# A change to a kernel

A Trainium2 kernel in raw Bass. Each change is traced through the code before it is run; then its result is given, and at the end why.

## The inputs

From the reference program:

~~~python
D_MODEL = 1024
BATCH = 1
SEQ = 1024
DEPTH = 1
DEC_BATCH = 8
DEC_SEQ = 1
PAST_LEN = 2048
PAGE_SIZE = 128
HEAD_DIM = 64
A_HEADS = 8
KV_HEADS = 2
GROUP = A_HEADS // KV_HEADS
CMP_STRIDE = 16
CMP_LEN = 2 * CMP_STRIDE
SEL_BLOCK = 64
N_SELECT = 16
WINDOW = 512
Q_BLOCK = 128
ATTN_SCALE = HEAD_DIM ** -0.5
B_HEADS = 8
B_DK = 128
B_DV = 64
HGRN_CHUNK = 32
D_FF = 4 * D_MODEL
DEEPNORM_ALPHA = (2.0 * DEPTH) ** 0.25
DEEPNORM_BETA = (8.0 * DEPTH) ** -0.25
LN_EPS = 1e-5
NEG = -1e30
FORCE = 1e6
Q_A = A_HEADS * HEAD_DIM
KV_A = 2 * KV_HEADS * HEAD_DIM
GATE_A = 3 * A_HEADS
Q_B = B_HEADS * B_DK
F_B = B_HEADS * B_DK
I_B = B_HEADS * B_DV
G_B = B_HEADS * B_DV
MERGE = 2 * D_MODEL
SPLITS = (Q_A, KV_A, KV_A, KV_A, GATE_A, Q_B, F_B, I_B, G_B, MERGE)
D_IN = Q_A + 3 * KV_A + GATE_A + Q_B + F_B + I_B + G_B + MERGE
kernel_name = 'nsa_hgrn2_deepnorm_hybrid_step'
~~~

The reference program's inputs, by name, type and shape:

~~~text
x_prompt: float32 [1, 1024, 1024]
x_sample: float32 [8, 1, 1024]
cache_cmp_kv: float32 [1, 160, 128, 2, 2, 64]
cache_sel_kv: float32 [1, 160, 128, 2, 2, 64]
cache_win_kv: float32 [1, 8, 512, 2, 2, 64]
state_hgrn: float32 [1, 8, 8, 128, 64]
page_table: int32 [8, 16]
w_in: float32 [1, 1024, 6424]
cmp_w: float32 [1, 2, 32, 64, 64]
cmp_pos: float32 [1, 2, 32, 64]
hgrn_lb_logits: float32 [2, 1024]
hgrn_norm_g: float32 [1, 64]
w_br_a: float32 [1, 512, 1024]
w_br_b: float32 [1, 512, 1024]
w_out: float32 [1, 1024, 1024]
ln1_g: float32 [1, 1024]
ln1_b: float32 [1, 1024]
w_up: float32 [1, 1024, 4096]
w_down: float32 [1, 4096, 1024]
ln2_g: float32 [1, 1024]
ln2_b: float32 [1, 1024]
~~~

## The kernel

This version passes the check below. Parts that the changes do not touch are left out, as marked.

~~~python
from contextlib import ExitStack
import numpy as np
import concourse.bass as bass
from concourse import mybir
F32 = mybir.dt.float32
F32R = mybir.dt.float32r
BF16 = mybir.dt.bfloat16
I32 = mybir.dt.int32
U32 = mybir.dt.uint32
ALU = mybir.AluOpType
ACT = mybir.ActivationFunctionType
AX = mybir.AxisListType
P = 128
D = 1024
KD = D // P
SEQ = 1024
NQ = SEQ // P
NB = 8
T = SEQ + NB
HD = 64
# ... lines 21 to 24 left out
NCMP_P = SEQ // STRIDE
NCMP_S = PAST // STRIDE
CMP_LEN = 32
WINDOW = 512
# ... lines 29 to 32 left out
DV = 64
CH = 32
NCH = SEQ // CH
F_FF = 4096
# ... lines 37 to 40 left out
NROW = NB * 8
# ... lines 42 to 73 left out
    at, out = 0, []
# ... lines 75 to 82 left out
RANK_C, RANK_J = 8, 5
# ... lines 84 to 98 left out
    at, out = 0, []
# ... lines 100 to 116 left out
        self.eng, self.sem, self.n = eng, sem, 0
# ... lines 118 to 121 left out
def hybrid_step(nc, x_p, x_s, c_cmp, c_sel, c_win, state, table, w_in, cmp_w, cmp_pos, lb_logits, norm_g,
                w_br_a, w_br_b, w_out, ln1_g, ln1_b, w_up, w_down, ln2_g, ln2_b, consts, kpos, dbias, before_d,
                y_p, y_s_out, cmp_p, sel_p, win_p, hg_p, cmp_s, sel_s, win_s, hg_s):
    with ExitStack() as ctx:
        def sb(name, shape, dt=F32):
            return ctx.enter_context(nc.sbuf_tensor(name, shape, dt))
        def sem(name):
            return ctx.enter_context(nc.semaphore(name))
        NC_ = consts.shape[1]
        K_at = (nc.sbuf_base + 31) // 32 * 32
        K = sb("consts_sb", [P, NC_])
        def const(name, rows=P):
# ... lines 134 to 136 left out
        at, n = CONSTS["cmpmask"]
# ... lines 138 to 146 left out
        aT_at = (nc.sbuf_base + 31) // 32 * 32
        aT = sb("aT", [P, 4, T])
        WR = 4
# ... lines 150 to 152 left out
        arena_at = (nc.sbuf_base + 31) // 32 * 32
        arena = sb("arena", [P, ARENA])
        PS = ctx.enter_context(nc.psum_tensor("PS", [P, 8, 512], F32))
        xh_kept = nc.dram_tensor("x_high_kept", [P, KD * T], F32).ap().rearrange("p (k t) -> p k t", k=KD)
        vd_kept = nc.dram_tensor("v_decode_kept", [NB, HG * DV], F32).ap()
        aT_kept = nc.dram_tensor("attn_kept", [P, 4 * SEQ], F32).ap().rearrange("p (j t) -> p j t", j=4)
        def rounded(name, base, at, *dims):
            assert base + 4 * (at + int(np.prod(dims))) <= arena_at + 4 * ARENA
            return nc.alloc_sbuf_tensor_at(name, [P, *dims], F32R, offset=base + 4 * at)
        def view(at, *dims, rows=P):
            n = int(np.prod(dims))
            assert at + n <= ARENA, (at, n)
            v = arena[0:rows, at:at + n]
            names = "abcd"[:len(dims)]
            if len(dims) > 1:
                v = v.rearrange(f"p ({' '.join(names)}) -> p {' '.join(names)}",
                                **{names[i]: dims[i] for i in range(1, len(dims))})
            return v
# ... lines 171 to 190 left out
        PT = [view(o + 1024 * i, 2, 512) for i in range(3)]; o += 3 * 1024
# ... lines 192 to 305 left out
        raw = view(o, 2, 8 * 256); o += 2 * 8 * 256
# ... lines 307 to 394 left out
        at, n = CONSTS["causal"][0], NB * DV
# ... lines 396 to 479 left out
        wdn = view(o + 2 * KD * P, 2, 2, D)
        wdl = rounded("w_down_low", arena_at, o + 2 * KD * P, 2, 2, D)
        wdh = rounded("w_down_high", arena_at, o + 2 * KD * P + 4 * D, 2, D)
# ... lines 483 to 487 left out
        x1 = view(o, NQ + 1, D)
        o += (NQ + 1) * D
        lng = view(o, 2, D); o += 2 * D
        o = max(o, 12 * T + KD * D + 16 + KD * T + 4 * 512)
# ... lines 492 to 498 left out
        ud = view(o, 2, 2, NB); o += 4 * NB
        whU = rounded("w_high_up", arena_at, 2 * D, 2, KD, P)
        assert 2 * D + 2 * KD * P <= 4 * T
        LN_ORDER = [0, NQ, *range(1, NQ)]
        UP_ORDER = [(0, 0), (0, 1), (1, 0), (1, 1), (0, 2), (1, 2)]
        UP_ORDER += [(i, ci) for i in range(2, F_FF // P) for ci in range(3)]
        def up_high(i):
# ... lines 506 to 519 stand in the diff
            units += [(wv, C_MG + P * i, P, None, None), (wv, C_MG + D + P * i, P, None, None),
                      (wbr, P * i, P, None, None)]
        U_U = len(units)
        wupv = w_up[0].rearrange("(k p) c -> p k c", p=P)
        wupv = (wupv[:, 0:4], wupv[:, 4:8])
        for i in range(F_FF // P):
# ... lines 526 to 531 left out
        f_ps, f_dve, ln_v, ln_r, ln_c = (sem("mix_ready"), sem("residual_done"), sem("variance_ready"), sem("norm_steps_act"),
                                         sem("ln_steps"))
        x1_s, xt1_ps, xt1_act, x1_sc = sem("x1_ready"), sem("x1_turned"), sem("x1_copied"), sem("x1_scaled")
        x1l_dve = sem("x1_low_parts")
        wd_in, wdh_act, wdl_dve = [sem(f"w_down{i}") for i in range(2)], sem("w_down_high"), sem("w_down_low")
# ... lines 537 to 544 stand in the diff
            return ((4, 6, 2)[s] if s < 3 else 4 * (s % 2) + 2) + ab
        def gate_value(s, ab):
            return sgb0[:, s, ab, :] if s < 3 else sgb[:, s % 2, ab, 0:T // 3]
        def gate_done(s, ab):
# ... lines 549 to 551 left out
        assert [3 + wstep(HG - 1, s) % 5 for s in (6, 7, 8, 9, 10)] == [3, 4, 5, 6, 7]
        def unit_done(n):
            if n < U_M:
                return u_ps, 3 * (n + 1)
            if n < U_U:
                i, part = (n - U_M) // 3, (n - U_M) % 3
                return g_ps, (gate_done(3 * i + 2, 0), gate_done(3 * i + 2, 1), products_done(3 * i + 2))[part]
            return u_ps, 3 * U_M + up_chunks(n - U_U)
        SPLITS_M, SPLITS_O = U_M, U_M + 2 * KD
        SPLITS_U = SPLITS_O + 7
        MIXED = NQ + 1
# ... lines 563 to 567 left out
        wdhL = [rounded(f"w_down_high_last{j}", wring_at, (U_U + F_FF // P - 4 + j) % WR * KD * P, D) for j in range(2)]
        assert KD * P == D
        def down_high(g, j):
            return wdhL[j][:, :] if g == NG - 1 else wdh[:, j, :]
        block = ctx.enter_context(nc.Block())
        @block.sync
        def _(sp):
            def load_unit(n):
                v, c, m, _, _ = units[n]
                if n >= WR:
                    sp.wait_ge(*unit_done(n - WR))
# ... lines 579 to 581 left out
            sp.dma_start(K[:, 0:P], consts[:, 0:P]).then_inc(c_in, 16)
# ... lines 583 to 673 left out
            for n in range(U_M + WR + 2, U_U):
# ... lines 675 to 677 left out
            for n in range(U_U, U_U + WR):
                load_unit(n)
            sp.wait_ge(m_dve2, NM)
            sp.dma_start(lng[:, 0, :], ln1_g.to_broadcast([P, D])).then_inc(ln_in, 16)
            sp.dma_start(lng[:, 1, :], ln1_b.to_broadcast([P, D])).then_inc(ln_in, 16)
            for p, t in enumerate(LN_ORDER):
                if p >= 2:
                    sp.wait_ge(f_dve, p - 1)
                src = x_p[0, P * t:P * (t + 1), :] if t < NQ else x_s[:, 0, :]
# ... lines 687 to 706 stand in the diff
                sp.wait_ge(y_s, half + 1)
                cols = slice(512 * half, 512 * (half + 1))
                sp.dma_start(y_p[0, P * (NQ - 1):SEQ, cols], x1[:, NQ - 1, cols]).then_inc(y_out, 16)
            sp.wait_ge(y_out, 16 * (NQ + 2))
        def split_product(pe, out, wh, wlow, xh, xlow, start=True, stop=True):
            tiles = len(wh)
            for k in range(tiles):
                for i, (w, x) in enumerate(((wh[k], xh[k]), (wh[k], xlow[k]), (wlow[k], xh[k]))):
                    mm = pe.matmul(out, w, x, start=(start and k == 0 and i == 0), stop=(stop and k == tiles - 1 and i == 2))
            return mm
        def first_halves(pe):
            pe.wait_ge(xh_in, 16)
            pe.wait_ge(wl_dve, U_IB + 1)
            for ci, (c0, cn) in enumerate(CHUNKS):
                if ci == 2:
# ... lines 722 to 725 left out
        def split_high(act, n, dst):
            m = units[n][2]
            act.wait_ge(w_in_s[n % WR], 32 * (n // WR + 1))
            act.activation(dst[:, :, 0:m], wring[:, n % WR, :, 0:m], ACT.Copy).then_inc(wh_act, 1)
# ... lines 730 to 734 left out
        def unit_matmuls(pe, n):
            v, c, m, _, _ = units[n]
            pe.wait_ge(w_in_s[n % WR], 32 * (n // WR + 1))
            pe.wait_ge(wl_dve, n + 1)
            if n == U_IB + 1:
                for tiles in (range(4), range(4, KD)):
                    if tiles[0]:
                        pe.wait_ge(xh_in, 48)
                    for ci, (c0, cn) in enumerate(CHUNKS):
                        if not tiles[0]:
                            pe.wait_ge(u_act, 3 * n + ci - 2)
# ... lines 746 to 767 left out
        def _(pe):
# ... lines 769 to 1188 left out
            for h in range(HG):
# ... lines 1190 to 1209 left out
                for t in range(NQ):
                    for j in range(4):
                        rows = slice(CH * j, CH * (j + 1))
# ... lines 1213 to 1225 left out
            def merge_gate(s, ab, h=None):
                i, ci = s // 3, s % 3
# ... lines 1228 to 1231 left out
                high = whM[:, 2 * (i % 2) + ab] if i else whH[:, n % 2]
# ... lines 1233 to 1264 left out
            for s in range(NM):
                i, ci = s // 3, s % 3
# ... lines 1267 to 1297 left out
            for p, t in enumerate(LN_ORDER):
# ... lines 1299 to 1302 left out
                def split(out, k, half, start=False, stop=False):
                    cols = slice(512 * half, 512 * (half + 1))
# ... lines 1305 to 1336 left out
                mm.then_inc(f_ps, 1)
# ... lines 1338 to 1341 left out
            def up(y):
                i, ci = UP_ORDER[y]
                c0, cn = CHUNKS[ci]
                if ci == 0:
                    pe.wait_ge(wl_dve, SPLITS_U + i + 1)
                if y >= 4:
                    pe.wait_ge(relu_act, y - 3)
                split_product(pe, PS[:, (y + 2) % 4, 0:cn], [up_high(i)[:, k] for k in range(KD)],
                              [wl[:, (U_U + i) % WR, k] for k in range(KD)], [x1h[:, k, c0:c0 + cn] for k in range(KD)],
                              [xl[:, k, c0:c0 + cn] for k in range(KD)]).then_inc(u_ps, 1)
            pe.wait_ge(x1l_dve, 2 * 4)
            pe.wait_ge(f_dve, NQ)
            up(0)
            pe.wait_ge(x1l_dve, 2 * 7)
            up(1)
            pe.wait_ge(f_dve, NQ + 1)
            up(2)
            turn_x1(NQ)
            up(3)
            pe.wait_ge(x1l_dve, 2 * (NQ + 1))
            up(4)
            up(5)
            def down_decode(g):
# ... lines 1365 to 1411 stand in the diff
            for t in range(NQ + 1):
                n = toks(t)
                if t == 3 or t == 8:
                    split_high(act, t // 8, whA[:, t // 8])
                for half in range(2):
                    act.wait_ge(xt_ps, 2 * t + half + 1)
                    act.activation(xhA[:, 4 * half:4 * half + 4, P * t:P * t + n],
                                   PS[:, 4 + 2 * (t % 2) + half, :].rearrange("p (j n) -> p j n", j=4)[:, :, 0:n], ACT.Copy
                                   ).then_inc(xt_act, 1)
            def unit_copy(n):
                v, c, m, dst, fn = units[n]
                for ci, (c0, cn) in enumerate(CHUNKS):
                    act.wait_ge(u_ps, 3 * n + ci + 1)
                    act.activation(dst[0:m, c0:c0 + cn], unit_out(3 * n + ci, m, cn), fn).then_inc(u_act, 1)
            def stage_q(n, parts=range(4)):
                cols = slice(512 * (n % 2), 512 * (n % 2 + 1))
                for p in parts:
                    two = p // 2
# ... lines 1430 to 1432 left out
                    dst = q2[two][0:HD, cols] if p % 2 else q1[two][HD * two:HD * (two + 1), cols]
                    act.activation(dst, q, ACT.Copy, scale=HD ** -0.5).then_inc(q_s, 1)
# ... lines 1435 to 1437 left out
            for n in range(NU_ATT):
# ... lines 1439 to 1441 left out
                if n == 2:
                    act.wait_ge(pos_in, 4 * 16)
                    act.activation(masks[:, :], K[:, 0:masks.shape[1]], ACT.Copy).then_inc(mk_act, 1)
# ... lines 1445 to 1449 left out
                if n == 5:
                    act.wait_ge(cp_dve, 3)
                    act.activation(kc1[0:HD, :, :], cmpK[:, 0:2, :], ACT.Copy).then_inc(cp_act, 1)
# ... lines 1453 to 1467 left out
            def exp(j):
# ... lines 1469 to 1475 left out
                two = j % 2
# ... lines 1477 to 1499 left out
            for j in range(NJ):
# ... lines 1501 to 1506 left out
                for e, (r, c0, c1) in enumerate(ev):
                    ins = act.activation(PT[j % 3][0:r, 0, c0:c1], PS[0:r, 4 + first_group[j] % 2, c0:c1], ACT.Copy)
# ... lines 1509 to 1576 left out
            def step_copy(h, s):
                i = wstep(h, s)
                act.wait_ge(w_ps, i + 1)
                dst = kkt[:, 4 * s:4 * s + 4, :] if s < 2 else Ub.rearrange("p (t j) v -> p t j v", j=4)[:, :, s - 4, :]
# ... lines 1581 to 1645 left out
            for s in range(3, NM):
                if s % 3 == 1 and s // 3 + 1 < KD:
                    i = s // 3 + 1
                    for ab in range(2):
                        act.wait_ge(*unit_done(U_M + 3 * (i - 2) + ab))
                        split_high(act, U_M + 3 * i + ab, whM[:, 2 * (i % 2) + ab])
                if s == NM - 4:
                    act.wait_ge(wo_in[1], 16)
                    for k in range(4, 7):
                        act.activation(out_high(k), wo[:, k], ACT.Copy).then_inc(wh_act, 1)
# ... lines 1656 to 1658 left out
            def mix_high(p):
                act.activation(xl[mixed(p)], mT[mixed(p)], ACT.Copy).then_inc(uh_act, 1)
# ... lines 1661 to 1666 left out
            for k in range(4):
                act.activation(out_high(k), wo[:, k], ACT.Copy).then_inc(wh_act, 1)
# ... lines 1669 to 1671 left out
                n = toks(LN_ORDER[p])
                act.wait_ge(ln_v, p + 1)
                act.activation(rstd[0:n, 0:1], mv[0:n, 1:2], ACT.Sqrt, bias=epsb[0:n, :]).then_inc(ln_r, 1)
            def relu(y):
# ... lines 1676 to 1682 stand in the diff
                if p == NQ:
                    for y in range(3):
                        relu(y)
                for half in range(2):
                    act.wait_ge(xt1_ps, 2 * p + half + 1)
                    act.activation(x1h[:, 4 * half:4 * half + 4, P * t:P * t + n],
                                   PS[:, 4 + 2 * (p % 2) + half, :].rearrange("p (j n) -> p j n", j=4)[:, :, 0:n], ACT.Copy
                                   ).then_inc(xt1_act, 1)
# ... lines 1691 to 1720 stand in the diff
                at = NQ + 1 + 4 * p
                act.activation(rstd2[0:n, t, 0:1], mv2[0:n, t, 1:2], ACT.Sqrt, bias=epsb[0:n, :]).then_inc(ln_r, 1)
                if p < NQ:
                    act.activation(rstd2[0:n, t, 2:3], mv2[0:n, t, 0:1], ACT.Copy, scale=-1.0).then_inc(ln_r, 1)
                    act.wait_ge(ln_r, at + 2)
                    act.wait_ge(l2_f, p + 1)
                    act.activation(rstd2[0:n, t, 2:3], rstd2[0:n, t, 2:3], ACT.Copy, scale=rstd2[0:n, t, 1:2]).then_inc(ln_r, 1)
                    act.wait_ge(ln_r, at + 3)
                    act.activation(x1[0:n, t, :], x1[0:n, t, :], ACT.Identity, scale=rstd2[0:n, t, 1:2],
                                   bias=rstd2[0:n, t, 2:3]).then_inc(ln_r, 1)
        @block.vector
        def _(dve):
            for t in range(NQ + 1):
# ... lines 1734 to 1736 left out
                for half in range(2):
                    dve.wait_ge(xt_act, 2 * t + half + 1)
                    s = (slice(None), slice(4 * half, 4 * half + 4), slice(P * t, P * t + n))
                    dve.tensor_tensor(xl[s], PS[:, 4 + 2 * (t % 2) + half, :].rearrange("p (j n) -> p j n", j=4)[:, :, 0:n],
                                      xhA[s].bitcast(F32), ALU.subtract).then_inc(xt_dve, 1)
# ... lines 1742 to 1746 left out
            for half in range(2):
                dve.tensor_scalar(idx[:, half, :], PS[:, 7, 0:NB], 16.0, const("half")[:, half:half + 1],
                                  ALU.mult, ALU.add).then_inc(ix_s, 1)
# ... lines 1750 to 1756 left out
            for c in range(2):
                s = slice(2 * c, 2 * c + 2)
                ins = dve.scalar_tensor_tensor(
# ... lines 1760 to 1770 left out
            def kv_copy(t):
                n = toks(t)
                one, two = PS[0:n, 4 + 2 * (t % 2), :], PS[0:n, 5 + 2 * (t % 2), :]
# ... lines 1774 to 1800 left out
            def low_k_second(p):
                br, cols = p // 8, slice(256 * (p // 2 % 4), 256 * (p // 2 % 4 + 1))
# ... lines 1803 to 1809 left out
            def slope_row(n, parts=range(4)):
                cols = slice(512 * (n % 2), 512 * (n % 2 + 1))
                for p in parts:
                    two = p // 2
# ... lines 1814 to 1848 left out
            def maxima(j):
# ... lines 1850 to 1854 left out
                if wc:
                    c0 = blocks(j)[-1][3]
                    ins = dve.tensor_reduce(nm[:, 1:2], sc[:, c0:c0 + NCMP_P], AX.X, ALU.max, negate=True)
# ... lines 1858 to 1880 left out
            def second(j):
# ... lines 1882 to 1887 left out
                for e, (r, c0, c1) in enumerate(ev):
                    ins = dve.tensor_copy(PT[j % 3][0:r, 1, c0:c1], PS[0:r, 4 + (first_group[j] + 1) % 2, c0:c1])
# ... lines 1890 to 1992 left out
                ds(dve.tensor_tensor(rk2, rk2, ranking("before").rearrange("p (j b) -> p j b", j=RANK_J), ALU.mult))
# ... lines 1994 to 2147 left out
            for h in range(HG):
# ... lines 2149 to 2152 left out
                for s in (2, 3):
                    i = wstep(h, s)
                    dve.wait_ge(w_ps, i + 1)
                    for j in range(4):
                        ins = dve.copy_predicated(atm[:, 4 * (s - 2) + j, :], maskb, PS[:, 3 + i % 5, P * j:P * (j + 1)])
# ... lines 2158 to 2163 left out
                for c in range(NCH):
# ... lines 2165 to 2168 left out
                    if c == 0:
                        ins = dve.tensor_copy(Sb[:, 0, :], Ub[:, 0, :])
                    else:
                        ins = dve.scalar_tensor_tensor(out=Sb[:, c, :], in0=Sb[:, c - 1, :], scalar=dec[:, c:c + 1],
# ... lines 2173 to 2198 left out
            for j in range(4):
                ins = dve.scalar_tensor_tensor(out=rT[:, j, SEQ:T], in0=PS[:, 2, 480 + NB * j:480 + NB * (j + 1)],
# ... lines 2201 to 2211 left out
            for s in range(NM):
                i, ci = s // 3, s % 3
# ... lines 2214 to 2242 left out
            def x1_low(p):
                t = LN_ORDER[p]
                for half in range(2):
                    dve.wait_ge(xt1_act, 2 * p + half + 1)
                    at = (slice(None), slice(4 * half, 4 * half + 4), slice(P * t, P * t + toks(t)))
                    dve.tensor_tensor(xl[at], PS[:, 4 + 2 * (p % 2) + half, :].rearrange("p (j n) -> p j n", j=4)[:, :, 0:toks(t)],
                                      x1h[at].bitcast(F32), ALU.subtract).then_inc(x1l_dve, 1)
# ... lines 2250 to 2256 left out
            for p, t in enumerate(LN_ORDER):
                dve.wait_ge(f_ps, p + 1)
# ... lines 2259 to 2262 left out
                if t < NQ:
                    dve.scalar_tensor_tensor(out=x1[:, t, :], in0=xr[:, p % 2, :], scalar=ALPHA,
                                             in1=PS[:, 2 * (p % 2):2 * (p % 2) + 2, :].rearrange("p a n -> p (a n)"),
                                             op0=ALU.mult, op1=ALU.add).then_inc(f_dve, 1)
                else:
# ... lines 2268 to 2275 left out
                    dve.tensor_tensor(y, y, PS[0:NB, 2 * (p % 2) + 1, :], ALU.add).then_inc(f_dve, 1)
# ... lines 2277 to 2283 left out
                if p == 5:
                    for i in range(2):
                        split_low(dve, U_U + i, SPLITS_U + i, up_high(i))
            x1_low(NQ)
            x1_scaled(NQ)
            dve.wait_ge(x1_sc, NQ + 1)
            def add_decode(bank):
# ... lines 2291 to 2306 stand in the diff
            def half_moments(t, half):
                n = toks(t)
                lc(dve.bn_stats(stats2[0:n, t, half, :], x1[0:n, t, 512 * half:512 * (half + 1)]))
            def variance(p):
# ... lines 2311 to 2317 left out
                return dve.reciprocal(rstd2[0:n, t, 1:2], rstd2[0:n, t, 0:1])
            def add_down(d, t, half, earlier):
                dve.wait_ge(dn_ps, d + 1)
                if earlier >= 0:
# ... lines 2322 to 2357 stand in the diff
            p = 0
            for e, (t, gs) in enumerate(LAST):
# ... lines 2360 to 2366 stand in the diff
                        dve.wait_ge(dn_dve, last_sum(e, half) + 1)
                        half_moments(t, half)
                if e == 1:
                    for half in range(2):
                        y = x1[0:NB, NQ, 512 * half:512 * (half + 1)]
                        lc(dve.tensor_tensor(y, y, PS[32 * half:32 * half + NB, 4, :], ALU.add))
# ... lines 2373 to 2378 left out
                if p < NQ:
                    reciprocal(p).then_inc(l2_f, 1)
# ... lines 2381 to 2387 left out
            for half in range(2):
                y = x1[:, NQ - 1, 512 * half:512 * (half + 1)]
                dve.scalar_tensor_tensor(out=y, in0=y, scalar=rstd2[:, NQ - 1, 1:2], in1=lng[:, 1, 512 * half:512 * (half + 1)],
                                         op0=ALU.mult, op1=ALU.add).then_inc(y_s, 1)
        @block.gpsimd
        def _(pool):
            def store(t):
                rows = slice(P * t, P * (t + 1))
# ... lines 2396 to 2400 left out
                if t >= NQ // 2:
                    rows = slice(P * t - WINDOW, P * (t + 1) - WINDOW)
# ... lines 2403 to 2473 left out
            def load_state(h):
                pool.dma_start(sth, state[0, :, h].rearrange("b k v -> k b v")).then_inc(st_in, 16)
                for half in range(2):
                    rows = vd_kept[4 * half:4 * (half + 1), DV * h:DV * (h + 1)].unsqueeze(0).to_broadcast([P, 4, DV])
                    pool.dma_start(vdh[half], rows).then_inc(st_in, 16)
# ... lines 2479 to 2482 left out
            for h in range(HG):
# ... lines 2484 to 2488 left out
                pool.tensor_tensor(sth, sth, dfk[:, 0, h, :].unsqueeze(2).to_broadcast([P, NB, DV]), ALU.mult).then_inc(sd_pool, 1)
                pool.wait_ge(vk_pool, 2 * (h + 1))
                pool.wait_ge(sd_pool, 3 * h + 1)
                for half in range(2):
                    s = sth[:, 4 * half:4 * (half + 1), :]
                    pool.tensor_tensor(s, s, vdh[half], ALU.add).then_inc(sd_pool, 1)
# ... lines 2495 to 2497 left out
                pool.dma_start(hg_s[0, :, h].rearrange("b k v -> k b v"), sth).then_inc(hgs_out, 16)
                if h + 1 < HG:
                    pool.wait_ge(hgs_out, 16 * (h + 1))
                    pool.wait_ge(dg_ps, h + 1)
# ... lines 2502 to 2513 stand in the diff
        'w_down', 'ln2_g', 'ln2_b']
_KV = (2, GROUPS, HD)
_OUTS = [(1, SEQ, D), (NB, 1, D), (1, 1, SEQ) + _KV, (1, 1, SEQ) + _KV, (1, 1, WINDOW) + _KV, (1, 1, HG, P, DV),
# ... lines 2517 to 2533 left out
~~~

## The check

Each version is built for the chip and then run in the instruction-level simulator with its race detector on. The run must end, and the outputs must be finite and agree with the reference within bounds. A version can fail by a data race, a semaphore race, a deadlock, NaN or inf, wrong values, a read of memory that it has not written, or a refusal by the build. The simulator fills memory that was never written with NaN and refuses most reads of bytes that still belong to an earlier tile.

## Change 1, to the kernel above

~~~diff
--- before.py
+++ after.py
@@ -506,14 +506,37 @@
             return whU[:, i] if i < 2 else whM[:, i % 2]
         def up_chunks(i):
             return (5, 6)[i] if i < 2 else 3 * (i + 1)
-        uT = [aT[:, :, :].rearrange("p (j s) t -> p j s t", s=2), view(0, 2, 2, T)]
-        uR = [rounded("hidden0", aT_at, 0, 2, 2, T), rounded("hidden1", arena_at, 0, 2, 2, T)]
         NG = F_FF // (2 * P)
+        NS = NG - 2
+        H_RAW, H_SUMS = 8 * P, 7 * P
+        D2 = 512
+        relu_out = aT[:, 0:2, :]
+        hidden_last = [(relu_out, rounded("hidden_low_a", aT_at, 0, 2, T), rounded("hidden_high_a", aT_at, 2 * T, 2, T)),
+                       (view(0, 2, T), rounded("hidden_low_b", arena_at, 0, 2, T), rounded("hidden_high_b", arena_at, 2 * T, 2, T))]
+        b_at = 4 * T + KD * T + 2 * KD * P
+        hp_at = [(arena_at, 0, arena_at, H_RAW), (arena_at, 2 * D, arena_at, 2 * D + H_RAW),
+                 (arena_at, b_at + 10 * D2, K_at, P + 4 * D2), (aT_at, 2 * T, aT_at, 2 * T + H_RAW)]
+        assert H_RAW + H_SUMS <= 2 * D and 2 * D + H_RAW + H_SUMS <= 4 * T and 2 * T + H_RAW + H_SUMS <= 4 * T
+        assert P + 4 * D2 + H_SUMS <= NC_ and b_at + 10 * D2 + H_RAW == 4 * T + KD * T + KD * D
+        hp_raw = [view(0, 8, P), view(2 * D, 8, P), view(b_at + 10 * D2, 8, P),
+                  aT[:, :, :].rearrange("p j t -> p (j t)")[:, 2 * T:2 * T + H_RAW].rearrange("p (a n) -> p a n", a=8)]
+        hp_low = [rounded(f"hidden_parts_low{p}", base, at, 8, P) for p, (base, at, _, _) in enumerate(hp_at)]
+        hp_high = [rounded(f"hidden_parts_high{p}", base, at, 7, P) for p, (_, _, base, at) in enumerate(hp_at)]
+        wd_raw = view(29792, 4, D2)
+        ws_raw = K[:, P:P + 4 * D2].rearrange("p (a n) -> p a n", a=4)
+        wp_high = rounded("w_down_parts_high", arena_at, b_at, 7, D2)
+        wq_low = rounded("w_down_quarters_low", arena_at, b_at + 7 * D2, 3, D2)
+        ws_low = rounded("w_down_sums_low", K_at, P, 4, D2)
+        def part_low(b):
+            return wq_low[:, b, :] if b < 3 else ws_low[:, b - 3, :]
+        PRODUCTS = ((1, 0, True), (3, 2, True), (4, 3, True), (6, 5, False), (2, 6, True), (7, 1, False), (5, 4, False))
+        def product(g, p, m):
+            return 28 * g + 7 * p + m
         LAST = [(0, (NG - 2,)), (1, (NG - 2,)), (2, (NG - 2, NG - 1)), (0, (NG - 1,)), (3, (NG - 2, NG - 1)), (1, (NG - 1,))]
         LAST += [(t, (NG - 2, NG - 1)) for t in range(4, NQ)]
         LN2_ORDER = [NQ, 2, 0, 3, 1, *range(4, NQ)]
         def last_sum(e, half):
-            return 16 * (NG - 2) + 2 * e + half
+            return product(NS, 0, 0) + 2 * e + half
         U_M = len(units)
         wbr = tuple(w[0].rearrange("(k p) c -> p k c", p=P) for w in (w_br_a, w_br_b))
         for i in range(KD):
@@ -537,8 +560,8 @@
         relu_act, sq_dve, uh_act, ul_dve = sem("relu_done"), sem("squared"), sem("mix_and_hidden_high"), sem("mix_and_hidden_low")
         dn_ps, dn_dve = sem("mlp_out"), sem("mlp_added")
         dd_ps, sqd_dve = sem("mlp_out_decode"), sem("squared_decode")
-        y_s, y_g, y_out = sem("y_ready_dve"), sem("y_ready_pool"), sem("y_stored")
-        l2_f, l2_g = sem("ln2_factors"), sem("ln2_gained")
+        y_s, y_g, y_out = sem("y_ready_dve"), sem("weight_sums_and_y_ready_pool"), sem("y_stored")
+        l2_f, l2_g = sem("ln2_factors"), sem("hidden_sums_and_ln2_gained")
         def gate_bank(s, ab):
             return ((0, 2, 0)[s] if s < 3 else 4 * (s % 2)) + ab
         def product_bank(s, ab):
@@ -687,20 +710,26 @@
                 sp.dma_start(xr[0:toks(t), p % 2, :], src).then_inc(xr_in[p % 2], 16)
             for g in range(NG):
                 if g == 0:
-                    sp.wait_ge(f_ps, NQ + 1)
-                if g >= 2:
-                    sp.wait_ge(dn_ps, 16 * (g - 1))
-                sp.dma_start(wdn[:, g % 2], w_down[0, 2 * P * g:2 * P * (g + 1), :].rearrange("(j p) c -> p j c", p=P)
-                             ).then_inc(wd_in[g % 2], 16)
-                if g == 0:
                     sp.wait_ge(x1_s, NQ + 1)
+                elif g <= NS:
+                    sp.wait_ge(y_g, 4 * g)
+                    sp.wait_ge(wdl_dve, 3 * (g - 1) + 1)
+                    sp.wait_ge(dd_ps, g)
+                if g == NS:
                     sp.dma_start(lng[:, 0, :], ln2_g.to_broadcast([P, D])).then_inc(ln2_in, 16)
                     sp.dma_start(lng[:, 1, :], ln2_b.to_broadcast([P, D])).then_inc(ln2_in, 16)
+                    sp.wait_ge(dn_ps, product(NS, 0, 0))
+                rows = w_down[0, 2 * P * g:2 * P * (g + 1), :]
+                if g < NS:
+                    sp.dma_start(wd_raw.rearrange("p (j h) n -> p j (h n)", j=2), rows.rearrange("(j p) c -> p j c", p=P)
+                                 ).then_inc(wd_in[g % 2], 16)
+                else:
+                    sp.dma_start(wdn[:, g % 2], rows.rearrange("(j p) c -> p j c", p=P)).then_inc(wd_in[g % 2], 16)
                 for n in range(U_U + WR + 2 * g, U_U + WR + 2 * (g + 1)):
                     if n < len(units):
                         load_unit(n)
             for p, t in enumerate(LN2_ORDER[:NQ]):
-                sp.wait_ge(y_g, p + 1)
+                sp.wait_ge(y_g, 4 * NS + p + 1)
                 dst = y_p[0, P * t:P * (t + 1), :] if t < NQ else y_s_out[:, 0, :]
                 sp.dma_start(dst, x1[0:toks(t), t, :]).then_inc(y_out, 16)
             for half in range(2):
@@ -1365,47 +1394,45 @@
                 pe.wait_ge(wd_in[g % 2], 16 * (g // 2 + 1))
                 pe.wait_ge(sqd_dve, 2 * (g + 1))
                 for c in range(4):
-                    j, cols = c // 2, slice(512 * (c % 2), 512 * (c % 2 + 1))
-                    mm = pe.matmul(PS[32 * c:32 * c + NB, 4, :], ud[:, g % 2, j, :], wdn[:, g % 2, j, cols],
+                    j, half = c // 2, c % 2
+                    rows = wd_raw[:, c, :] if g < NS else wdn[:, g % 2, j, 512 * half:512 * (half + 1)]
+                    mm = pe.matmul(PS[32 * c:32 * c + NB, 4, :], ud[:, g % 2, j, :], rows,
                                    start=(g == 0), stop=(g == NG - 1), skip_group_check=True)
                 mm.then_inc(dd_ps, 1)
-            def down(g):
-                pe.wait_ge(wdl_dve, g + 1)
-                pe.wait_ge(ul_dve, MIXED + 2 * (g + 1))
-                u, w = uR[g % 2], wdl[:, g % 2]
-                for t in range(NQ):
-                    tk = slice(P * t, P * t + P)
-                    for half in range(2):
-                        d, cols = 16 * g + 2 * t + half, slice(512 * half, 512 * (half + 1))
-                        if d >= 3:
-                            pe.wait_ge(dn_dve, d - 2)
-                        split_product(pe, PS[:, 5 + d % 3, :], [u[:, j, 1, tk] for j in range(2)],
-                                      [u[:, j, 0, tk] for j in range(2)], [wdh[:, j, cols] for j in range(2)],
-                                      [w[:, j, cols] for j in range(2)]).then_inc(dn_ps, 1)
-                    if t == 1:
-                        down_decode(g + 1)
+            def down(g, p):
+                pe.wait_ge(ul_dve, MIXED + 4 * g + p + 1)
+                for m, (a, b, first) in enumerate(PRODUCTS):
+                    d = product(g, p, m)
+                    if p == 0 and m in (0, 2, 3):
+                        pe.wait_ge(wdl_dve, 3 * g + max(m, 1))
+                    if d >= 3:
+                        pe.wait_ge(dn_dve, d - 2)
+                    for i, (h, w) in enumerate(((hp_high[p][:, a - 1, :], wp_high[:, b, :]), (hp_high[p][:, a - 1, :], part_low(b)),
+                                                (hp_low[p][:, a, :], wp_high[:, b, :]))):
+                        mm = pe.matmul(PS[:, 5 + d % 3, :], h, w, start=(first and i == 0), stop=(i == 2), skip_group_check=True)
+                    mm.then_inc(dn_ps, 1)
             def down_last():
                 for e, (t, gs) in enumerate(LAST):
                     tk = slice(P * t, P * t + P)
-                    pe.wait_ge(wdl_dve, gs[-1] + 1)
-                    pe.wait_ge(ul_dve, MIXED + 2 * (gs[-1] + 1))
+                    pe.wait_ge(wdl_dve, 3 * NS + gs[-1] - NS + 1)
+                    pe.wait_ge(ul_dve, MIXED + 4 * NS + 2 * (gs[-1] - NS + 1))
                     gj = [(g, j) for g in gs for j in range(2)]
                     for half in range(2):
                         d, cols = last_sum(e, half), slice(512 * half, 512 * (half + 1))
                         pe.wait_ge(dn_dve, d - 2)
-                        split_product(pe, PS[:, 5 + d % 3, :], [uR[g % 2][:, j, 1, tk] for g, j in gj],
-                                      [uR[g % 2][:, j, 0, tk] for g, j in gj], [down_high(g, j)[:, cols] for g, j in gj],
+                        split_product(pe, PS[:, 5 + d % 3, :], [hidden_last[g % 2][2][:, j, tk] for g, j in gj],
+                                      [hidden_last[g % 2][1][:, j, tk] for g, j in gj], [down_high(g, j)[:, cols] for g, j in gj],
                                       [wdl[:, g % 2, j, cols] for g, j in gj]).then_inc(dn_ps, 1)
                     if e == 0:
                         down_decode(NG - 1)
             for g in range(NG):
                 if g >= 1:
-                    for y in range(6 * g, 6 * g + 6):
-                        up(y)
-                        if y == 8:
-                            down_decode(0)
-                if 1 <= g < NG - 1:
-                    down(g - 1)
+                    for c in range(6):
+                        up(6 * g + c)
+                        if c == 1 and g <= NS or c == 2 and g == NG - 1:
+                            down_decode(g - 1)
+                        if c >= 2 and g <= NS:
+                            down(g - 1, c - 2)
             down_last()
         @block.scalar
         def _(act):
@@ -1676,7 +1703,11 @@
                 i, ci = UP_ORDER[y]
                 c0, cn = CHUNKS[ci]
                 act.wait_ge(u_ps, 3 * U_M + y + 1)
-                act.activation(uT[i // 2 % 2][:, i % 2, 0, c0:c0 + cn], PS[:, (y + 2) % 4, 0:cn], ACT.Relu).then_inc(relu_act, 1)
+                if i >= 2 and i % 2 == 0 and ci == 0:
+                    act.wait_ge(sq_dve, 4 * min(i // 2, NS) + max(i - 2 * NS, 0))
+                    act.wait_ge(sqd_dve, i)
+                dst = hidden_last[1][0] if i // 2 == NG - 1 else relu_out
+                act.activation(dst[:, i % 2, c0:c0 + cn], PS[:, (y + 2) % 4, 0:cn], ACT.Relu).then_inc(relu_act, 1)
             for p, t in enumerate(LN_ORDER):
                 n = toks(t)
                 deviation(p)
@@ -1691,30 +1722,59 @@
                 if p == 4:
                     for i in range(2):
                         split_high(act, U_U + i, up_high(i))
-            for i in range(F_FF // P):
-                g = i // 2
-                if g >= 2:
-                    act.wait_ge(dn_ps, 16 * (g - 1))
-                for y in range(max(3, up_chunks(i - 1)) if i else 3, up_chunks(i)):
-                    relu(y)
-                if i == 0:
-                    act.wait_ge(*unit_done(U_U))
-                    split_high(act, U_U + 2, up_high(2))
-                act.wait_ge(sq_dve, i + 1)
-                act.activation(uR[g % 2][:, i % 2, 1, 0:SEQ], uT[g % 2][:, i % 2, 0, 0:SEQ], ACT.Copy).then_inc(uh_act, 1)
-                if 1 <= i < F_FF // P - 2:
-                    split_high(act, U_U + i + 2, up_high(i + 2))
-                if i == F_FF // P - 2:
-                    act.wait_ge(wd_in[g % 2], 16 * (g // 2 + 1))
-                    act.wait_ge(*unit_done(U_U + i - 1))
-                    for j in range(2):
-                        ins = act.activation(wdhL[j][:, :], wdn[:, g % 2, j], ACT.Copy)
-                    ins.then_inc(wdh_act, 1)
-                if i % 2 == 1 and g < NG - 1:
-                    act.wait_ge(wd_in[g % 2], 16 * (g // 2 + 1))
-                    if g >= 1:
-                        act.wait_ge(dn_ps, 16 * g)
-                    act.activation(wdh[:, :, :], wdn[:, g % 2], ACT.Copy).then_inc(wdh_act, 1)
+            def parts_high(g, p):
+                act.wait_ge(l2_g, 4 * (4 * g + p + 1))
+                act.activation(hp_high[p][:, :, :], hp_raw[p][:, 1:8, :], ACT.Copy).then_inc(uh_act, 1)
+            def quarters_high(g):
+                act.wait_ge(wd_in[g % 2], 16 * (g // 2 + 1))
+                if g:
+                    act.wait_ge(dn_ps, product(g, 0, 0))
+                act.activation(wp_high[:, 0:3, :], wd_raw[:, 1:4, :], ACT.Copy).then_inc(wdh_act, 1)
+            def sums_high(g, two):
+                act.wait_ge(y_g, 4 * g + 2 * (two + 1))
+                act.activation(wp_high[:, 3 + 2 * two:5 + 2 * two, :], ws_raw[:, 2 * two:2 * two + 2, :], ACT.Copy).then_inc(wdh_act, 1)
+            def up_split(i):
+                act.wait_ge(*unit_done(U_U + i - 2))
+                split_high(act, U_U + i, up_high(i))
+            def hidden_high(i):
+                act.wait_ge(sq_dve, 4 * NS + i - 2 * NS + 1)
+                act.wait_ge(dn_ps, product(NS, 0, 0))
+                raw, _, high = hidden_last[i // 2 % 2]
+                act.activation(high[:, i % 2, 0:SEQ], raw[:, i % 2, 0:SEQ], ACT.Copy).then_inc(uh_act, 1)
+            relu(3)
+            relu(4)
+            up_split(2)
+            relu(5)
+            up_split(3)
+            for g in range(1, NS + 1):
+                quarters_high(g - 1)
+                parts_high(g - 1, 0)
+                sums_high(g - 1, 0)
+                relu(6 * g)
+                parts_high(g - 1, 1)
+                sums_high(g - 1, 1)
+                parts_high(g - 1, 2)
+                relu(6 * g + 1)
+                parts_high(g - 1, 3)
+                relu(6 * g + 2)
+                up_split(2 * g + 2)
+                for c in range(3, 6):
+                    relu(6 * g + c)
+                up_split(2 * g + 3)
+            for i in range(2 * NS, 2 * NS + 2):
+                hidden_high(i)
+            act.wait_ge(wd_in[NS % 2], 16 * (NS // 2 + 1))
+            act.activation(wdh[:, :, :], wdn[:, NS % 2], ACT.Copy).then_inc(wdh_act, 1)
+            for c in range(3):
+                relu(6 * (NG - 1) + c)
+            act.wait_ge(wd_in[(NG - 1) % 2], 16 * ((NG - 1) // 2 + 1))
+            for j in range(2):
+                ins = act.activation(wdhL[j][:, :], wdn[:, (NG - 1) % 2, j], ACT.Copy)
+            ins.then_inc(wdh_act, 1)
+            hidden_high(F_FF // P - 2)
+            for c in range(3, 6):
+                relu(6 * (NG - 1) + c)
+            hidden_high(F_FF // P - 1)
             for p, t in enumerate(LN2_ORDER):
                 n = toks(t)
                 act.wait_ge(ln_v, NQ + 1 + p + 1)
@@ -2291,16 +2351,36 @@
                 for half in range(2):
                     y = x1[0:NB, NQ, 512 * half:512 * (half + 1)]
                     lc(dve.tensor_tensor(y, y, PS[64 + 32 * half:64 + 32 * half + NB, bank, :], ALU.add))
+            def square_decode(i):
+                u = (hidden_last[1][0] if i // 2 == NG - 1 else relu_out)[:, i % 2, SEQ:T]
+                dve.wait_ge(relu_act, up_chunks(i))
+                dve.tensor_tensor(ud[:, (i // 2) % 2, i % 2, :], u, u, ALU.mult).then_inc(sqd_dve, 1)
+            def square_quarters(g, p):
+                dve.wait_ge(relu_act, up_chunks(2 * g + 1))
+                if g:
+                    dve.wait_ge(dn_ps, product(g - 1, p, 7))
+                u = relu_out[:, :, 0:SEQ].rearrange("p j (h t) -> p j h t", h=2)[:, :, :, P * p:P * (p + 1)]
+                dve.tensor_tensor(hp_raw[p][:, 0:4, :].rearrange("p (j h) t -> p j h t", j=2), u, u, ALU.mult).then_inc(sq_dve, 1)
+            def parts_low(g, p):
+                dve.wait_ge(uh_act, MIXED + 4 * g + p + 1)
+                dve.tensor_tensor(hp_low[p][:, 1:8, :], hp_raw[p][:, 1:8, :], hp_high[p][:, :, :].bitcast(F32), ALU.subtract
+                                  ).then_inc(ul_dve, 1)
+            def quarters_low(g):
+                dve.wait_ge(wdh_act, 3 * g + 1)
+                dve.tensor_tensor(wq_low[:, :, :], wd_raw[:, 1:4, :], wp_high[:, 0:3, :].bitcast(F32), ALU.subtract).then_inc(wdl_dve, 1)
+            def sums_low(g, two):
+                dve.wait_ge(wdh_act, 3 * g + two + 2)
+                dve.tensor_tensor(ws_low[:, 2 * two:2 * two + 2, :], ws_raw[:, 2 * two:2 * two + 2, :],
+                                  wp_high[:, 3 + 2 * two:5 + 2 * two, :].bitcast(F32), ALU.subtract).then_inc(wdl_dve, 1)
             def square(i):
-                u = uT[(i // 2) % 2][:, i % 2, 0, :]
+                u = hidden_last[i // 2 % 2][0][:, i % 2, 0:SEQ]
                 dve.wait_ge(relu_act, up_chunks(i))
-                dve.tensor_tensor(u[:, 0:SEQ], u[:, 0:SEQ], u[:, 0:SEQ], ALU.mult).then_inc(sq_dve, 1)
-                dve.tensor_tensor(ud[:, (i // 2) % 2, i % 2, :], u[:, SEQ:T], u[:, SEQ:T], ALU.mult).then_inc(sqd_dve, 1)
+                dve.tensor_tensor(u, u, u, ALU.mult).then_inc(sq_dve, 1)
             def hidden_low(i):
-                g = i // 2
-                dve.wait_ge(uh_act, MIXED + i + 1)
-                dve.tensor_tensor(uR[g % 2][:, i % 2, 0, 0:SEQ], uT[g % 2][:, i % 2, 0, 0:SEQ],
-                                  uR[g % 2][:, i % 2, 1, 0:SEQ].bitcast(F32), ALU.subtract).then_inc(ul_dve, 1)
+                raw, low, high = hidden_last[i // 2 % 2]
+                dve.wait_ge(uh_act, MIXED + 4 * NS + i - 2 * NS + 1)
+                dve.tensor_tensor(low[:, i % 2, 0:SEQ], raw[:, i % 2, 0:SEQ], high[:, i % 2, 0:SEQ].bitcast(F32), ALU.subtract
+                                  ).then_inc(ul_dve, 1)
             def weights_low(i):
                 if i < F_FF // P:
                     split_low(dve, U_U + i, SPLITS_U + i, up_high(i))
@@ -2322,36 +2402,72 @@
                     dve.wait_ge(dn_dve, earlier + 1)
                 y = x1[:, t, 512 * half:512 * (half + 1)]
                 dve.tensor_tensor(y, y, PS[:, 5 + d % 3, :], ALU.add).then_inc(dn_dve, 1)
+            def add_product(g, p, m):
+                d = product(g, p, m)
+                dve.wait_ge(dn_ps, d + 1)
+                if m in (1, 5, 6):
+                    dve.wait_ge(dn_dve, d if m == 1 else d - 1)
+                elif g:
+                    dve.wait_ge(dn_dve, product(g - 1, p, 7))
+                t, half = ((p + 4, 1), (p + 4, 1), (p, 0), (p + 4, 0), (p, 1), (p + 4, 0), (p, 0))[m]
+                sums = PS[:, 5 + d % 3, :]
+                if m == 6:
+                    y = x1[:, t, :].rearrange("p (h n) -> p h n", h=2)
+                    ins = dve.tensor_tensor(y, y, sums.unsqueeze(1).to_broadcast([P, 2, 512]), ALU.add)
+                else:
+                    y = x1[:, t, 512 * half:512 * (half + 1)]
+                    ins = dve.tensor_tensor(y, y, sums, ALU.subtract if m == 4 else ALU.add)
+                ins.then_inc(dn_dve, 1)
+            def add_pair(g, p):
+                for m in range(7):
+                    add_product(g, p, m)
             def last_weights_low():
-                dve.wait_ge(wdh_act, NG)
+                dve.wait_ge(wdh_act, 3 * NS + 2)
                 dve.wait_ge(dd_ps, NG)
                 for j in range(2):
                     ins = dve.tensor_tensor(wdl[:, (NG - 1) % 2, j], wdn[:, (NG - 1) % 2, j], wdhL[j][:, :].bitcast(F32), ALU.subtract)
                 ins.then_inc(wdl_dve, 1)
-            for g in range(NG - 1):
-                square(2 * g)
-                if g == 0:
-                    weights_low(2)
-                hidden_low(2 * g)
-                if g >= 1:
-                    weights_low(2 * g + 2)
-                square(2 * g + 1)
-                if g == 0:
-                    hidden_low(1)
-                    weights_low(3)
+            square_decode(0)
+            weights_low(2)
+            square_decode(1)
+            for p in range(4):
+                square_quarters(0, p)
+            weights_low(3)
+            for g in range(1, NS + 1):
+                if g >= 2:
+                    square_quarters(g - 1, 3)
+                quarters_low(g - 1)
+                parts_low(g - 1, 0)
+                sums_low(g - 1, 0)
+                sums_low(g - 1, 1)
+                parts_low(g - 1, 1)
+                if g >= 2:
+                    weights_low(2 * g + 1)
+                parts_low(g - 1, 2)
+                square_decode(2 * g)
+                add_pair(g - 1, 0)
+                weights_low(2 * g + 2)
+                parts_low(g - 1, 3)
+                if g == NS:
+                    square(2 * g)
+                add_pair(g - 1, 1)
+                add_pair(g - 1, 2)
+                square_decode(2 * g + 1)
+                if g == NS:
+                    square(2 * g + 1)
                 else:
-                    for t in range(NQ):
-                        if t == 1:
-                            hidden_low(2 * g + 1)
-                        if t == 2:
-                            weights_low(2 * g + 3)
-                        for half in range(2):
-                            d = 16 * (g - 1) + 2 * t + half
-                            add_down(d, t, half, d - 16)
-                dve.wait_ge(wdh_act, g + 1)
-                dve.wait_ge(dd_ps, g + 1)
-                dve.tensor_tensor(wdl[:, g % 2], wdn[:, g % 2], wdh[:, :, :].bitcast(F32), ALU.subtract).then_inc(wdl_dve, 1)
+                    for p in range(3):
+                        square_quarters(g, p)
+                add_pair(g - 1, 3)
+            weights_low(2 * NS + 3)
+            for j in range(2):
+                hidden_low(2 * NS + j)
             for i in (F_FF // P - 2, F_FF // P - 1):
+                square_decode(i)
+                if i == F_FF // P - 2:
+                    dve.wait_ge(wdh_act, 3 * NS + 1)
+                    dve.wait_ge(dd_ps, NS + 1)
+                    dve.tensor_tensor(wdl[:, NS % 2], wdn[:, NS % 2], wdh[:, :, :].bitcast(F32), ALU.subtract).then_inc(wdl_dve, 1)
                 square(i)
                 hidden_low(i)
             dve.wait_ge(ln2_in, 32)
@@ -2360,7 +2476,7 @@
                 whole = gs[-1] == NG - 1
                 for half in range(2):
                     split = [x for x in range(e) if LAST[x][0] == t]
-                    add_down(last_sum(e, half), t, half, last_sum(split[0], half) if split else last_sum(t - NQ, half))
+                    add_down(last_sum(e, half), t, half, last_sum(split[0], half) if split else product(NS, 0, 0) - 1)
                     if e == 0 and half == 1:
                         last_weights_low()
                     if whole:
@@ -2502,12 +2618,37 @@
                     load_state(h + 1)
             pool.wait_ge(w_ps, wstep(HG - 1, 8) + 1)
             pool.tensor_copy(aM[:, :, SEQ:T], aTd[:, :, :]).then_inc(am_pool, 1)
+            def hidden_sums(g, p):
+                pool.wait_ge(sq_dve, 4 * g + p + 1)
+                h, n = hp_raw[p], 4 * (4 * g + p)
+                pool.tensor_tensor(h[:, 5, :], h[:, 1, :], h[:, 0, :], ALU.subtract).then_inc(l2_g, 1)
+                pool.tensor_tensor(h[:, 4, :], h[:, 0, :], h[:, 2, :], ALU.add).then_inc(l2_g, 1)
+                pool.wait_ge(l2_g, n + 1)
+                pool.tensor_tensor(h[:, 6, :], h[:, 2, :], h[:, 5, :], ALU.subtract).then_inc(l2_g, 1)
+                pool.wait_ge(l2_g, n + 3)
+                pool.tensor_tensor(h[:, 7, :], h[:, 3, :], h[:, 6, :], ALU.subtract).then_inc(l2_g, 1)
+            def weight_sums(g):
+                pool.wait_ge(wd_in[g % 2], 16 * (g // 2 + 1))
+                if g:
+                    pool.wait_ge(dn_ps, product(g, 0, 0))
+                w, n = ws_raw, 4 * g
+                pool.tensor_tensor(w[:, 0, :], wd_raw[:, 0, :], wd_raw[:, 1, :], ALU.subtract).then_inc(y_g, 1)
+                pool.tensor_tensor(w[:, 1, :], wd_raw[:, 2, :], wd_raw[:, 0, :], ALU.subtract).then_inc(y_g, 1)
+                pool.wait_ge(y_g, n + 1)
+                pool.tensor_tensor(w[:, 2, :], wd_raw[:, 2, :], w[:, 0, :], ALU.subtract).then_inc(y_g, 1)
+                pool.wait_ge(y_g, n + 3)
+                pool.tensor_tensor(w[:, 3, :], w[:, 2, :], wd_raw[:, 3, :], ALU.subtract).then_inc(y_g, 1)
+            for g in range(NS):
+                for p in range(3):
+                    hidden_sums(g, p)
+                weight_sums(g)
+                hidden_sums(g, 3)
             pool.wait_ge(ln2_in, 32)
             for p, t in enumerate(LN2_ORDER[:NQ]):
                 pool.wait_ge(ln_r, NQ + 1 + 4 * p + 4)
                 y = x1[0:toks(t), t, :]
                 pool.tensor_tensor(y, y, lng[0:toks(t), 0, :], ALU.mult).then_inc(l2_g, 1)
-                pool.wait_ge(l2_g, p + 1)
+                pool.wait_ge(l2_g, 16 * NS + p + 1)
                 pool.tensor_tensor(y, y, lng[0:toks(t), 1, :], ALU.add).then_inc(y_g, 1)
 _INS = ['x_prompt', 'x_sample', 'cache_cmp_kv', 'cache_sel_kv', 'cache_win_kv', 'state_hgrn', 'page_table', 'w_in',
         'cmp_w', 'cmp_pos', 'hgrn_lb_logits', 'hgrn_norm_g', 'w_br_a', 'w_br_b', 'w_out', 'ln1_g', 'ln1_b', 'w_up',
~~~

### Trace

1. The diff, hunk by hunk.
 - Layout: `uT`/`uR` go. `hp_raw/hp_low/hp_high` (4 token pairs), `wd_raw`, `ws_raw`, `wp_high`, `wq_low`, `ws_low`, `PRODUCTS` and `hidden_last` come in.
 - Semaphores: `y_g` and `l2_g` also count sums.
 - Sync: w_down goes to `wd_raw` for g<NS=14 and to `wdn` for 14 and 15; waits change.
 - PE: `down(g, p)` does 7 products in banks 5..7; decode stays in bank 4.
 - Act: relu waits, `parts_high`, `quarters_high`, `sums_high`, `hidden_high`.
 - DVE: quarter squares, low parts, `add_product`.
 - Pool: `hidden_sums`, `weight_sums`.

2. Algebra. Hidden index 2j+h gives A11=0, A21=1, A12=2, A22=3. The sums are 4=A11+A12, 5=A21-A11, 6=A12-A21+A11, 7=A22-A12+A21-A11. The weights in `wp_high` are B12, B21, B22, B11-B12, B21-B11, B21-B11+B12, and the last minus B22.
 Banks repeat every 3 products, so m3 (start False) adds onto m0, m5 onto m2, and m6 onto m0+m3. m4 restarts m1's bank.
 - C22 = m0+m1 = A21B12+A22B22.
 - C11 = P2+P0+P3+P6: P2+P3+P0 leaves A11B21+A12B21-A21B21+A21B11; adding P6 gives A11B11+A12B21.
 - C12 = (P0+P3+P6)-P4 = A11B12+A12B22.
 - C21 = (P0+P3)+(P2+P5) = A21B11+A22B21.
 The target tuple `((p+4,1),(p+4,1),(p,0),(p+4,0),(p,1),(p+4,0),(p,0))`, with m6 added to both halves and m4 subtracted, matches all four.

3. Do the PSUM bits support partial reads? The Trainium skill (PSUM) says `first_mm` clears the bank's bits, later matmuls add where set, and a synchronised read in mid-group is allowed. PE waits `dn_dve, d - 2`, which is the add of product d-3 in that bank. Each pair's m0, m1, m2 start True, and the preceding users of those banks are m4, m5, m6. At p=1, d=7,8,9 the banks are 6,7,5; m3 (d=10) is again 6. Consistent.

4. Space. b_at = 4128+8256+2048 = 14432. `wp_high` takes 14432..18016, `wq_low` to 19552, `hp_raw[2]` to 20576, matching the assert. hp0 takes 0..1920 and hp1 2048..3968, over `whU` (2048..4096). hp3 takes aT 2064..3984, past `relu_out` (0..2064). In K, `ws_raw` is 128..2176 and `hp_high[2]` is 2176..3072.
 The offsets of `x1` and `lng` are partly unprinted. If x1 starts at 20576, it ends at 29792 and `wd_raw` equals `lng`, which fits the reworked waits. `NC_` and the K constants needed after LN1 (`epsb` is unprinted) cannot be decided here; an assert guards the size.

5. First overwrites. `square_quarters(0, p)` waits `relu_act` 6, so all six first up products are complete and `whU` is free. `up(2)` had waited `f_dve, NQ + 1`, so the mixing reads of the old output weights are also complete. `wd_raw` g=0 waits `x1_s, NQ + 1`, the wait previously used before reloading lng. `wp_high` and `ws_raw` follow its `wd_in`. No early write is shown.

6. Reload of `wd_raw` for g. Readers are pool (`y_g, 4*g`), Act then DVE quarters (`wdl_dve, 3*(g-1)+1`; `quarters_low` waits for Act), and PE decode (`dd_ps, g`). At g=14 these precede the ln2 loads. `wdn` then waits `dn_ps` 392, so every product has read `wp_high`, `wq_low` and hp2. All readers are covered.

7. Reuse of hidden parts. `square_quarters(g,p)` waits `dn_ps, product(g-1,p,7)`. Pool waits `sq_dve`, Act `l2_g`, DVE `uh_act`, PE `ul_dve`: a chain for raw, sums, high and low. The low tensor overwrites raw at equal indices 1..7, and products use only those. Pool's dependent sums wait n+1 for h5 and n+3 for h6. Could h4's increment satisfy n+1? The Trainium skill (GPSIMD) has completion joining all cores, and core k finishes its share of N before N+1; N therefore cannot be outrun by N+1's completion. h5 comes first, so the count serves.

8. Weight parts. Pool `weight_sums(g)` and Act `quarters_high(g)` wait `dn_ps` 28g. `sums_high` waits `y_g` 4g+2 and 4g+4. `wdl_dve` rises 3 per g; PE waits 3g+1 at m0 (parts 0..2), 3g+2 at m2 (part 3), 3g+3 at m3 (part 5). Each part is low-split before its product.

9. Add order. m1 waits `dn_dve` d for m0 on one half; m5 waits d-1, covering m3; m6 waits d-1, covering m2 and m4. For g>=1 the others wait on `product(g-1,p,7)`. The last sums wait on 392 adds.

10. Is there a deadlock at a middle trip, g=5? PE: up(30), up(31), decode(4), up(32), down(4,0). DVE before `add_pair(4,0)` needs `square_decode(10)`, i.e. relu_act 33, i.e. up(32), which PE issues before down(4,0). Act reaches relu(32) after `parts_high(4,3)`, which needs `square_quarters(4,3)` at the head of DVE's trip, waiting on `dn_ps` 112 from trip 4.
 up(33) needs `weights_low(11)`, before add_pair 0. `weights_low(12)` needs `up_split(12)`, after relu(32) with unit_done 33; its unit was loaded by sync at g=4.
 `square_decode(11)` needs relu(35): up(35) follows down(4,2), whose adds precede it. `square_quarters(5,0..2)` need down(4,2) finished, and `add_pair(4,3)` then frees down(4,3). No cycle.

11. First trip. Relu 3 and 4, then `up_split(2)` on unit_done count 5, relu 5, `up_split(3)` on 6. DVE: decode square 0 at relu_act 5, weights 2, decode square 1 at 6, four quarters. PE's trip 1 needs `sqd_dve` 2 and `wl_dve` for i=2. All reachable.

12. Last trips. At g=14 relu(84) waits `sq_dve` 56 and `sqd_dve` 28. `square(28)` and `square(29)` make it 58; `hidden_high` waits `dn_ps` 392 before aT 2T..4T. Relu(90) waits 58/30, then writes arena 0..2T, freed by that 392. Act's `wdh` copy is `wdh_act` 43, wdhL 44; DVE waits 43 and 44. wdhL occupies the slots of units 28 and 29, finished by u_ps for y=92.
 DVE's `square(30)` precedes `hidden_high(30)`, which precedes relu(93..95) and `square_decode(31)`. decode(14) at c=2 needs `sqd_dve` 30 and the eighth `wd_in[0]` load: both occur. decode(15) precedes `last_weights_low`. No stall.

13. `ud` reuse: `square_decode(2g)` has no `dd_ps` wait. Is decode(g-2) finished? It waits for relu of up(6g+2), which PE issued after decode(g-1); the skill's TensorE page gives matmuls completing in program order. For i=30, up(92) follows decode(13), the last reader of slot 1. Closed. Relu's overwrite of decode columns waits `sqd_dve, i`.

14. Operands: pool touches only SBUF; each DVE add has one PSUM input, m6's as a zero-step broadcast; F32R parts are written through F32R handles. Final counters `4 * NS + p + 1` and `16 * NS + p + 1` match 4 and 16 increments per g. The three-term split keeps near-fp32 accuracy and the sums grow only a little.

15. Weighing: no fault is found in the printed lines. The riskiest access is the reuse of `lng` and K; `x1_s, NQ + 1` and the `y_g`, `wdl_dve`, `dd_ps` waits cover what is visible, while unprinted constants in K remain a residual doubt. The forecast is a pass.

Verdict before the run: it passes the check (chance of passing: 79 in 100).

### Result

The version failed with a data race.

~~~text
RaceCondition: Single-core race (core 0)
WRITE(w_down_sums_low_94) without proper synchronization with prior op READ(consts_sb) which is Pool instruction #180, but this WRITE is only synchronized with Pool instructions through #179.
Prior Instruction I-22550 :  PL TensorTensor wait:S[weight_sums_and_y_ready_pool]>=1 out=[dt.float32@consts_sb_set+1152:[[3428, 128], [1, 512]]] in=[dt.float32@arena_set+30816:[[32328, 128], [1, 512]], dt.float32@consts_sb_set+128:[[3428, 128], [1, 512]]] op=AluOpType.subtract  update:S[weight_sums_and_y_ready_pool]++1
Current Instruction I-20341 : DVE TensorTensor wait:S[w_down_high]>=2 out=[dt.float32r@w_down_sums_low_94_set:[[2048, 128], [1, 1024]]] in=[dt.float32@consts_sb_set+128:[[3428, 128], [1, 1024]], dt.float32@w_down_parts_high_92_set+1536:[[3584, 128], [1, 1024]]] op=AluOpType.subtract  update:S[w_down_low]++1
~~~

## Trying a fix

The message's WRITE is `sums_low(0, 0)` on DVE: `ws_low` shares the bytes of `ws_raw`, so it replaces sums 0 and 1, from offset 128. The READ, Pool #180, is the third subtraction of `weight_sums(0)`, which reads `w[:, 0, :]` there, writes `w[:, 2, :]` and makes the third increment of `y_g`. DVE waits `wdh_act` 2, from `sums_high(0, 0)`, whose added line waits only `4 * g + 2 * (two + 1)`, that is 2. This covers #178 and #179, not #180. The repair has to put the third increment before the first pair's copy. Raising the Act wait to 4g+3 does so for both engines, and leaves `two=1` at 4g+4. There the fourth subtraction, reader of `w[:, 2, :]`, is already counted. Hidden sums already wait for all four.

~~~diff
--- before.py
+++ after.py
@@ -1732,5 +1732,5 @@
                 act.activation(wp_high[:, 0:3, :], wd_raw[:, 1:4, :], ACT.Copy).then_inc(wdh_act, 1)
             def sums_high(g, two):
-                act.wait_ge(y_g, 4 * g + 2 * (two + 1))
+                act.wait_ge(y_g, 4 * g + 3 + two)
                 act.activation(wp_high[:, 3 + 2 * two:5 + 2 * two, :], ws_raw[:, 2 * two:2 * two + 2, :], ACT.Copy).then_inc(wdh_act, 1)
             def up_split(i):
~~~

Count 4g+3 is reached only with the reader of `w[:, 0, :]` complete, since the fourth subtraction itself waits for that count. Pool's third subtraction waits for nothing from Act, so the later wait closes no cycle, and no total changes. The other in-place low splits have their readers counted. What remains is a second fault behind this first-trip stop, most likely in the reused columns of K or in the last trips; a pass is expected. Chance of passing: 77 in 100.

The patched version passed the check.

The run confirms that the race is gone and that no second fault appears in this check; the patched version was not run on a chip. The patch cures the fault. "The repair has to put the third increment before the first pair's copy" is too strong: only DVE's write must wait. Act's copy merely reads, so its overlap with the third sum is given up. A `y_g` wait in `sums_low` would serve instead.

## Why change 1 failed

The rule comes from the message and the code: a write must be ordered after every earlier reader of its bytes, not only after their producer. Before the change, the in-place split of `wdn` into `wdl` waited `wdh_act` for Act's copy and `dd_ps` for PE's decode read, its two other readers.

A chip is exposed too: the Trainium skill (architecture) calls unsynced concurrent access a real hazard, and Pool could take low parts for raw sums. No chip run shows how often.

The trace in hindsight. Step 8 is where it went wrong, though its counts are right: "`sums_high` waits `y_g` 4g+2 and 4g+4 ... Each part is low-split before its product." It followed each sum forward to its product and never asked who else reads `w[:, 0, :]`. Two printed lines showed it: `ws_low = rounded("w_down_sums_low", K_at, P, 4, D2)` shares its base with `ws_raw`, and the third sum has `w[:, 0, :]` as an input.

Step 7 did meet this in-place pattern for the hidden parts, where `parts_high` waits for all four sums and so closes it; for the first pair of weight sums `sums_high` waited for two.

Step 6 listed the readers of `wd_raw` only, not those of `ws_raw`. Step 15 named the reuse of `lng` and K as the riskiest access, then cited `y_g` and `wdl_dve` waits that guard the reload by sync, not the DVE write. The trace named no fault, and its claim in step 15 that the waits cover what is visible was false.

To carry over. Where an instruction overwrites bytes that others read, as a low-part split does to its raw operand in place, list every earlier instruction that reads those bytes, the later steps of a sum chain included. Check that the overwriting engine's waits, direct or through another engine, cover each of them.
